# A change to a kernel

A Trainium2 kernel in Tile. Each change is traced through the code before it is run; then its result is given, and at the end why.

## The inputs

From the reference program:

~~~python
D_MODEL = 1024
BATCH = 1
SEQ = 1024
DEPTH = 1
D_MIX = D_MODEL
HEAD_DIM = 64
ATTN_WIDTH = D_MIX // 2
CONV_WIDTH = D_MIX - ATTN_WIDTH
N_HEADS = ATTN_WIDTH // HEAD_DIM
N_KV_HEADS = 2
GQA_GROUP = N_HEADS // N_KV_HEADS
KV_WIDTH = N_KV_HEADS * HEAD_DIM
N_CONV_GROUPS = CONV_WIDTH // HEAD_DIM
WINDOW = 128
CONV_K = 3
IN_WIDTH = ATTN_WIDTH + 2 * KV_WIDTH + 3 * CONV_WIDTH
N_KEYS = 128
N_EXPERTS = N_KEYS * N_KEYS
PEER_HEADS = 8
PEER_TOPK = 16
D_KEY = 256
D_HALF = D_KEY // 2
PEER_CHUNK = 128
EPS = 1e-6
NEG = -1e30
kernel_name = "hybrid_swa_sink_shortconv_peer_adaln"
_drawn_inputs = setup_inputs
def setup_inputs(seed: int = 0) -> dict:
    key = jax.random.key(seed)
    ks = jax.random.split(key, 20)
    D = D_MODEL
    f32 = jnp.float32
    return {
        "x": jax.random.normal(ks[0], (BATCH, SEQ, D), f32),
        "c": jax.random.normal(ks[1], (BATCH, D), f32),
        "w_ada": jax.random.normal(ks[2], (D, 6 * D), f32) * D ** -0.5,
        "b_ada": jax.random.normal(ks[3], (6 * D,), f32) * 0.02,
        "norm1_g": 1.0 + 0.02 * jax.random.normal(ks[4], (D,), f32),
        "w_in": jax.random.normal(ks[5], (D, IN_WIDTH), f32) * D ** -0.5,
        "b_in": jax.random.normal(ks[6], (IN_WIDTH,), f32) * 0.02,
        "attn_sinks": jax.random.normal(ks[7], (N_HEADS,), f32) * 0.5,
        "conv_w": jax.random.normal(ks[8], (CONV_K, CONV_WIDTH), f32) * CONV_K ** -0.5,
        "attn_out_g": 1.0 + 0.02 * jax.random.normal(ks[9], (ATTN_WIDTH,), f32),
        "conv_out_g": 1.0 + 0.02 * jax.random.normal(ks[10], (CONV_WIDTH,), f32),
        "w_out": jax.random.normal(ks[11], (D_MIX, D), f32) * D_MIX ** -0.5,
        "b_out": jax.random.normal(ks[12], (D,), f32) * 0.02,
        "norm2_g": 1.0 + 0.02 * jax.random.normal(ks[13], (D,), f32),
        "w_query": jax.random.normal(ks[14], (D, PEER_HEADS * D_KEY), f32) * D ** -0.5,
        "peer_keys1": jax.random.normal(ks[15], (PEER_HEADS, N_KEYS, D_HALF), f32) * D_HALF ** -0.5,
        "peer_keys2": jax.random.normal(ks[16], (PEER_HEADS, N_KEYS, D_HALF), f32) * D_HALF ** -0.5,
        "peer_u": jax.random.normal(ks[17], (N_EXPERTS, D), f32) * D ** -0.5,
        "peer_v": jax.random.normal(ks[18], (N_EXPERTS, D), f32) * PEER_HEADS ** -0.5,
        "final_g": 1.0 + 0.02 * jax.random.normal(ks[19], (D,), f32),
    }
def setup_inputs(seed=0):
    import zlib
    import numpy as np
    out = dict(_drawn_inputs(seed))
    spreads = {}
    factors = {'norm1_g': 2.99,
     'b_in': 2.671,
     'attn_sinks': 173.701,
     'attn_out_g': 14.636,
     'conv_out_g': 14.258,
     'b_out': 10.459,
     'norm2_g': 10.682,
     'final_g': 21.519}
    for name, (base, spread) in spreads.items():
        noise = np.random.default_rng([zlib.crc32(name.encode()), seed]).standard_normal(out[name].shape)
        drawn = base * np.exp(spread * noise) if base else spread * noise
        out[name] = __import__('jax').numpy.asarray(drawn.astype(out[name].dtype))
    for name, factor in factors.items():
        out[name] = (out[name] * factor).astype(out[name].dtype)
    return out
~~~

## The kernel

This version passes the check below. Parts that the changes do not touch are left out, as marked.

~~~python
from contextlib import ExitStack
import concourse.bass as bass
import concourse.tile as tile
from concourse import mybir
from concourse.masks import make_identity
from concourse._compat import with_exitstack
F32 = mybir.dt.float32
F32R = mybir.dt.float32r
BF16 = mybir.dt.bfloat16
I32 = mybir.dt.int32
U32 = mybir.dt.uint32
AF = mybir.ActivationFunctionType
ALU = mybir.AluOpType
PSUM = bass.MemoryType.PSUM
P = 128
T = 1024
D = 1024
NT = T // P
NC = D // P
NK = 128
# ... lines 21 to 36 stand in the diff
V_N2 = 74
V_MG = 82
V_CW = 90
V_C = 102
# ... lines 41 to 54 stand in the diff
    tc: tile.TileContext,
    x: bass.AP,
    vecs: bass.AP,
    w_ada: bass.AP,
    b_ada: bass.AP,
    w_in: bass.AP,
# ... lines 61 to 70 left out
):
    nc = tc.nc
    cst = ctx.enter_context(tc.tile_pool(name="cst", bufs=1))
    dr = ctx.enter_context(tc.tile_pool(name="dr", bufs=1, space=bass.MemoryType.DRAM))
# ... lines 75 to 92 left out
    hDH = cst.tile([P, NC, WD], F32R, name="hDH")
    hDL = cst.tile([P, NC, WD], F32R, name="hDL")
    x1_d = [dr.tile([P, D], F32, name=f"x1d{i}") for i in range(NT)]
    h2_d = {i: dr.tile([P, D], F32, name=f"h2d{i}") for i in SPARSE}
    a2_d = dr.tile([1, D], F32, name="a2_d")
    g2_d = dr.tile([1, D], F32, name="g2_d")
    s2_d = dr.tile([1, D], F32, name="s2_d")
    G_d = dr.tile([NTG, P, NK * TG], F32, name="G_d")
    idx = {}
    gates = {}
    def rms_rstd(srcs, dst, junk_pool, name):
        n = len(srcs)
        ss = cst.tile([P, n], F32, tag="ss", name=f"ss_{name}", bufs=2)
        for i, s in enumerate(srcs):
            junk = junk_pool.tile([P, D], BF16, tag="junk", name=f"junk_{name}{i}")
            nc.scalar.activation(junk, s, AF.Square, accum_out=ss[:, i : i + 1])
        rt = cst.tile([P, n], F32, tag="rt", name=f"rt_{name}", bufs=2)
        nc.scalar.activation(rt, ss, AF.Sqrt, scale=1.0 / D, bias=eps)
        nc.vector.reciprocal(dst, rt)
    def top16(vals, v, ix):
        nc.vector.max(v[:, 0:8], vals)
        nc.vector.max_index(ix[:, 0:8], v[:, 0:8], vals)
# ... lines 115 to 128 stand in the diff
        nc.gpsimd.memset(mask, 0.0)
        nc.gpsimd.affine_select(
            mask[:, :P], mask[:, :P], pattern=[[1, P]], compare_op=ALU.is_gt, fill=NEG, base=0, channel_multiplier=-1
        )
        nc.gpsimd.affine_select(
            mask[:, P:], mask[:, P:], pattern=[[-1, P]], compare_op=ALU.is_ge, fill=NEG, base=0, channel_multiplier=1
        )
        sel = fs.tile([P, 8, 16], F32, name="sel")
        nc.gpsimd.memset(sel, 0.0)
        for i in range(8):
            nc.gpsimd.memset(sel[0:64, i, 2 * i : 2 * i + 1], 1.0)
# ... lines 140 to 146 stand in the diff
        nc.gpsimd.iota(
            iotaA, pattern=[[1, 16], [0, 64]], base=0, channel_multiplier=0, allow_small_or_imprecise_dtypes=True
        )
        class Weights:
            def __init__(self, key):
                self.src = [(w_in, k) for k in range(18)] + [(w_out, k) for k in range(NC)]
                self.src += [(w_query, k) for k in range(16)]
                self.key, self.at, self.ready = key, 0, []
# ... lines 155 to 160 left out
                raw = fs.tile([P, NC, P], F32, tag="wraw", name=f"raw_{name}", bufs=2)
                nc.sync.dma_start(raw.rearrange("p c j -> p (c j)"), dram[k])
                H = fs.tile([P, NC, P], F32R, tag="wH", name=f"H_{name}", bufs=2)
# ... lines 164 to 173 left out
        class Front:
            def __init__(self, tiles, chunks, hH, hL, pool, key):
                self.tiles, self.hH, self.hL, self.fp, self.key = tiles, hH, hL, pool, key
                self.n = len(tiles)
# ... lines 178 to 183 stand in the diff
                return self.fp.tile([P, 512], F32, tag="s", name=name, bufs=4)
            def big(self, name):
                return self.fp.tile([P, 8 * self.W], F32, tag="big", name=name, bufs=2)
            def lin(self, name):
# ... lines 188 to 194 stand in the diff
                            nc.tensor.matmul(
                                ps[:, :w], wt[:, c, :], h[:, c, o : o + w], start=(k == 0), stop=(k == 3 * NC - 1)
                            )
                            k += 1
                    res.append((slice(o, o + w), ps[:, :w], a, n))
# ... lines 200 to 203 left out
            def norm_T(self, xb, rstd, A, sh, name):
                for i in range(self.n):
                    nc.vector.tensor_scalar(xb[:, i, :], xb[:, i, :], rstd[:, i : i + 1], None, op0=ALU.mult)
# ... lines 207 to 213 stand in the diff
                            )
                        nc.scalar.activation(
                            hf[:, o : o + w], pt[:, :w], AF.Identity, scale=A[:, c : c + 1], bias=sh[:, c : c + 1]
# ... lines 217 to 223 left out
            def att_scores(self, j, qo):
# ... lines 225 to 229 left out
                def small(tag):
                    return cst.tile([P, 8], F32, tag=tag, name=f"{tag}{i}", bufs=2)
                mx = small("mx")
# ... lines 233 to 239 stand in the diff
                                ps[:, jj * 256 : jj * 256 + wd],
                                qo[pr, 2 * m2 + jj, q0 : q0 + P],
# ... lines 242 to 274 left out
                for m2, kv, s in S:
                    for jj in range(2):
                        h = 4 * kv + 2 * m2 + jj
                        nc.vector.tensor_scalar(s[:, jj, lo:], s[:, jj, lo:], ri[:, h : h + 1], None, op0=ALU.mult)
# ... lines 279 to 289 stand in the diff
                                    m = 2 * m2 + jj
                                    nc.tensor.transpose(
                                        pt[:, m * P : (m + 1) * P], s[:, jj, half * P : (half + 1) * P], ident
                                    )
                        pT = self.fp.tile([P, 512], F32, tag="pT", name=f"pTs{i}_{kv}{half}", bufs=2)
# ... lines 295 to 303 left out
            def run(self, extra=None, dense=True, modulate1=None):
                key, fp, W, n = self.key, self.fp, self.W, self.n
                t0 = self.tiles[0]
                xb = self.load_x("xa")
                rstd1 = cst.tile([P, n], F32, tag="rstd1", name=f"rstd1_{key}")
                rms_rstd([xb[:, i, :] for i in range(n)], rstd1, fp, f"n1_{key}")
# ... lines 310 to 316 stand in the diff
                    bias = vec[:, V_BIN + blk : V_BIN + blk + 1]
# ... lines 318 to 324 stand in the diff
                        elif blk == B_K:
                            o = t0 * P + sl.start
# ... lines 327 to 333 stand in the diff
                                )
# ... lines 335 to 341 stand in the diff
                    for kind in range(3):
                        blk = 6 + 3 * cb + kind
                        if kind != 2:
                            if nxt < n and pend is None:
# ... lines 346 to 352 stand in the diff
                            for sl, ps, a, nn in res:
                                nc.scalar.activation(cc[:, sl], ps, AF.Identity, bias=bias)
                        elif kind == 1:
                            z = self.tmp(f"z{key}_{cb}")
# ... lines 357 to 369 left out
                        else:
                            for sl, ps, a, nn in res:
                                nc.vector.scalar_tensor_tensor(
                                    mixr[:, 4 + cb, sl], ps, bias, cv[:, sl], op0=ALU.add, op1=ALU.mult
                                )
                        if pend is not None:
                            self.att_out(pend[0], qo, pend[1])
# ... lines 377 to 387 stand in the diff
                    for (o, w, a, _), ps in zip(self.chunks, pss):
                        nc.tensor.matmul(ps[:16, :w], sel[:, m, :], sq[:, o : o + w], start=(m == 0), stop=(m == 7))
                for (o, w, a, _), ps in zip(self.chunks, pss):
                    nc.scalar.activation(hr[:, o : o + w], ps[:16, :w], AF.Sqrt, scale=1.0 / 64, bias=eps[:16, :])
                    nc.vector.reciprocal(hr[:, o : o + w], hr[:, o : o + w])
# ... lines 393 to 399 stand in the diff
                            mixr[:, m, o : o + w],
                            vec[:, V_MG + m : V_MG + m + 1],
                            pb[:, :w],
                            op0=ALU.mult,
# ... lines 404 to 420 stand in the diff
                            )
                        xs = x1[:, a : a + nn, m * P : (m + 1) * P]
# ... lines 423 to 429 stand in the diff
                    nc.sync.dma_start(x1_d[i], x1[:, j, :])
                self.norm_T(x1, rstd2, A2, acol[:, 24:32], "b")
                if not dense:
                    bc = self.big(f"bc{key}")
                    nc.sync.dma_start(bc[:, 0:D], a2_d[0].partition_broadcast(P))
                    nc.sync.dma_start(bc[:, D : 2 * D], s2_d[0].partition_broadcast(P))
                    for j, i in enumerate(self.tiles):
# ... lines 437 to 443 stand in the diff
                    nc.sync.dma_start(ky, keysT[hs])
# ... lines 445 to 454 stand in the diff
                                qq[:, (a + i) * P : (a + i + 1) * P],
                                ky,
# ... lines 457 to 461 left out
                    for j, i in enumerate(self.tiles):
                        if hs == 0:
                            tb[i] = sl_.tile([P, 2, 16, 8], BF16, tag="tb", name=f"tb{i}", bufs=ND)
                        if s == 0:
                            tvs[j] = sl_.tile([P, 2, 16], F32, tag=f"tv{j}", name=f"tv{i}_{h}", bufs=2)
                        ti = sl_.tile([P, 16], U32, tag="ti", name=f"ti{i}_{hs}", bufs=4)
                        top16(S[:, j * P : (j + 1) * P], tvs[j][:, s, :], ti)
# ... lines 469 to 475 stand in the diff
                scv[i] = sl_.tile([P, 8, 16], F32, tag="scv", name=f"scv{i}", bufs=ND)
                ci[i] = sl_.tile([P, 8, 16], U32, tag="ci", name=f"ci{i}", bufs=ND)
            cand = sl_.tile([P, 80], F32, tag="cand", name=f"cand{i}_{h}", bufs=2)
            v1, v2 = tv[:, 0, :], tv[:, 1, :]
            nc.vector.tensor_scalar(cand[:, 0:16], v2, v1[:, 0:1], None, op0=ALU.add)
            nc.vector.tensor_tensor(
# ... lines 482 to 484 left out
                op=ALU.add,
            )
            nc.vector.tensor_scalar(cand[:, 72:80], v1[:, 8:16], v2[:, 0:1], None, op0=ALU.add)
# ... lines 488 to 494 stand in the diff
            gsu = sl_.tile([P, 8], F32, tag="gs", name=f"gs{i}")
            nc.vector.tensor_reduce(gsu, g3, axis=mybir.AxisListType.X, op=ALU.add)
            nc.vector.reciprocal(gsu, gsu)
            gk = gt.rearrange("p (k h) -> p k h", h=8)
            nc.vector.tensor_tensor(gk, gk, gsu.unsqueeze(1).to_broadcast([P, 16, 8]), op=ALU.mult)
# ... lines 500 to 502 left out
            t0 = sl_.tile([P, P], U32, tag="t0", name=f"t0_{i}")
# ... lines 504 to 518 left out
            for s, cc in ((0, ca), (1, cb)):
                e = sl_.tile([P, P], F32, tag=f"e{s}", name=f"e{i}{s}", bufs=2)
                for q in range(2):
                    sl = slice(64 * q, 64 * q + 64)
# ... lines 523 to 530 left out
                    for m in (8, 4, 2):
                        nc.vector.tensor_tensor(eq[:, 0:m, :], eq[:, 0:m, :], eq[:, m : 2 * m, :], op=ALU.add)
                    nc.vector.tensor_tensor(e[:, sl], eq[:, 0, :], eq[:, 1, :], op=ALU.add)
                ef.append(e)
            return ef
# ... lines 536 to 542 stand in the diff
                    if kk == 0:
                        nc.vector.tensor_scalar(acc, w[:, 0, :], sc[:, 0:1], None, op0=ALU.mult)
                    else:
                        nc.vector.scalar_tensor_tensor(
                            acc, w[:, k, :], sc[:, kk : kk + 1], acc, op0=ALU.mult, op1=ALU.add
# ... lines 548 to 561 stand in the diff
        def modulate1(fp):
            for n in range(4):
                ada_col(n, ada_acc(fp, n))
            nc.vector.scalar_tensor_tensor(
                A1, acol[:, 8:16], 1.0, vec[:, V_N1 : V_N1 + NC], op0=ALU.add, op1=ALU.mult
            )
        def ada_rest(fp, n):
            acc = ada_acc(fp, n)
            hs = slice((n % 2) * 512, (n % 2) * 512 + 512)
            if n < 10:
                ada_col(n, acc)
# ... lines 573 to 583 stand in the diff
                nc.vector.scalar_tensor_tensor(r, r, 1.0, n2, op0=ALU.add, op1=ALU.mult)
                nc.sync.dma_start(a2_d[:, hs], r[0:1, :])
                if n == 9:
                    nc.vector.scalar_tensor_tensor(
# ... lines 588 to 600 stand in the diff
            gT = gg.tile([P, P], F32, tag="gT", name=f"gT{i}", bufs=2)
            nc.scalar.copy(eT.rearrange("p a b -> p (a b)"), pt[:, : 2 * P])
            nc.scalar.copy(gT, pt[:, 2 * P : 3 * P])
            tg0 = DENSE.index(i) * (P // TG)
            for tg in range(P // TG):
                stg = gg.tile([P, NK, TG], F32, tag="stg", name=f"stg{i}_{tg}")
                for q in range(TG // 4):
                    t0 = tg * TG + q * 4
                    oh2 = gg.tile([P, 4, NK], F32, tag="oh2", name=f"oh2_{i}_{t0}", bufs=2)
                    nc.vector.tensor_tensor(
                        oh2,
                        iota4.rearrange("p e t -> p t e"),
                        eT[:, 1, t0 : t0 + 4].unsqueeze(2).to_broadcast([P, 4, NK]),
                        op=ALU.is_equal,
                    )
                    oh1 = gg.tile([P, NK, 4], BF16, tag="oh1", name=f"oh1_{i}_{t0}", bufs=2)
                    nc.vector.tensor_tensor(
                        oh1, iota4, eT[:, 0, t0 : t0 + 4].unsqueeze(1).to_broadcast([P, NK, 4]), op=ALU.is_equal
                    )
                    og = gg.tile([P, 4, NK], F32, tag="og", name=f"og_{i}_{t0}", bufs=2)
                    nc.gpsimd.tensor_tensor(
                        og,
                        oh1.rearrange("p e t -> p t e"),
# ... lines 624 to 630 stand in the diff
                        )
                    nc.scalar.copy(
                        stg[:, :, q * 4 : q * 4 + 4].rearrange("p e t -> p t e"),
                        ps.rearrange("p (t e) -> p t e", t=4),
# ... lines 635 to 731 stand in the diff
        Gt = {}
        def load_G(k):
            g = dp.tile([P, NTG, CB * TG], F32, tag="G", name=f"Gb{k}", bufs=2)
            nc.sync.dma_start(
                g, G_d.rearrange("g p f -> p g f")[:, :, k * CB * TG : (k + 1) * CB * TG]
# ... lines 737 to 746 left out
        def load_V(b, hf):
            L = dp.tile([P, 512], F32R, tag="VL", name=f"VL{b}_{hf}", bufs=2 * CB)
            raw = dp.tile([P, 512], F32, tag="V", name=f"V{b}_{hf}", bufs=2)
            nc.sync.dma_start(raw, peer_v[b * P : (b + 1) * P, hf * 512 : hf * 512 + 512])
            H = dp.tile([P, 512], F32R, tag="VH", name=f"VH{b}_{hf}", bufs=2 * CB)
# ... lines 752 to 758 stand in the diff
                sl = slice(a * P, (a + n) * P)
                ps = ps_d.tile([P, 512], F32, tag="a", name=f"A{b}_{a}")
                k = 0
                for u, h in ((UH, hDH), (UH, hDL), (UL, hDH)):
                    for c in range(NC):
                        nc.tensor.matmul(
# ... lines 765 to 770 stand in the diff
                w3 = w.rearrange("p (g t) -> p g t", t=TG)
                nc.vector.tensor_tensor(w3, w3, g, op=ALU.mult)
                H = dp.tile([P, WD], F32R, tag="WH", name=f"WH{b}", bufs=CB + 1)
                nc.scalar.copy(H, w)
                L = dp.tile([P, WD], F32R, tag="WL", name=f"WL{b}", bufs=CB + 1)
                nc.vector.tensor_tensor(L, w, H.bitcast(F32), op=ALU.subtract)
                Wp[b] = (H, L)
            return post
        def V(k, hf, t):
            hs = slice(hf * 512, hf * 512 + 512)
            ts_ = slice(t * P, (t + 1) * P)
            ps = ps_v.tile([P, 512], F32, tag="v", name=f"V{k}_{hf}_{t}")
            n = 0
            for b in range(k * CB, (k + 1) * CB):
                WH, WL = Wp[b]
                VH, VL = Vp[b, hf]
                for w, v in ((WH, VH), (WH, VL), (WL, VH)):
                    nc.tensor.matmul(ps, w[:, ts_], v, start=(n == 0), stop=(n == 3 * CB - 1))
# ... lines 789 to 797 stand in the diff
        for k in range(nk):
            if k + 1 < nk:
                seq.append(("A", (k + 1) * CB))
            seq += [("V", k, hf, t) for hf in range(2) for t in range(ND)]
# ... lines 802 to 806 left out
        post = None
        for u in seq:
            if u[0] == "A":
                b = u[1]
                if b + 1 < NK:
# ... lines 812 to 818 stand in the diff
                    post()
                    post = None
                nxt, cost, nload = V(k, hf, t), 2.6, 1
            yield cost * 0.5
            if post is not None:
                post()
            post = nxt
            for _ in range(nload):
                if todo:
                    load_V(*todo.pop(0))
            if u[0] == "V" and t == ND - 1 and k + 1 < nk:
# ... lines 830 to 838 stand in the diff
    def cols(v):
        return v.reshape(-1, P).T
# ... lines 841 to 844 left out
        for base in (1280, 1792, 768):
# ... lines 846 to 851 left out
    vecs = np.concatenate(
# ... lines 853 to 862 left out
        axis=1,
# ... lines 864 to 899 left out
~~~

## The check

Each version is built for the chip and then run in the instruction-level simulator with its race detector on. The run must end, and the outputs must be finite and agree with the reference within bounds. A version can fail by a data race, a semaphore race, a deadlock, NaN or inf, wrong values, a read of memory that it has not written, or a refusal by the build. The simulator fills memory that was never written with NaN and refuses most reads of bytes that still belong to an earlier tile. Tile gives a tile its slot at its first write; tiles of one tag take their slots in the order in which the code first writes them, while other ready work may be reordered; a deadlock over slots is found when the kernel is built.

## Change 1, to the kernel above

~~~diff
--- before.py
+++ after.py
@@ -21,16 +21,18 @@
 EPS = 1e-6
 NEG = -1e30
 LOW = -3.0e38
-DENSE = [0, 1, 2, 3, 4]
+SPARSE = [0, 1, 2]
+DENSE = [3, 4, 5, 6, 7]
 DENSE_CH = [(0, 3), (3, 2)]
-SPARSE = [5, 6, 7]
-SPARSE_CH = [(0, 3)]
 ND = len(DENSE)
 WD = ND * P
 TG = 32
 NTG = WD // TG
 CB = 4
-SPREAD = 1.03
+SPREAD = 0.96
+RATE_F = 0.4
+RATE_G = 0.6
+ORDERED = {mybir.EngineType.PE, mybir.EngineType.DVE, mybir.EngineType.Activation, mybir.EngineType.Pool}
 V_BADA = 0
 V_BIN = 48
 V_N1 = 66
@@ -41,14 +43,19 @@
 V_BO = 110
 V_NCOL = 118
 B_K = 4
-def merge(*streams):
-    live = [[0.0, float(total), gen] for gen, total in streams]
-    while live:
-        s = min(live, key=lambda e: e[0] / e[1])
-        try:
-            s[0] += next(s[2])
-        except StopIteration:
-            live.remove(s)
+class Beside:
+    def __init__(self, gen):
+        self.gen, self.due, self.done = gen, 0.0, 0
+    def run(self, cost, rate):
+        self.due += cost * rate
+        while self.due >= 1.0 and self.gen is not None:
+            self.due -= 1.0
+            self.done += 1
+            if next(self.gen, None) is None:
+                self.gen = None
+    def rest(self):
+        while self.gen is not None:
+            self.run(1.0, 1.0)
 @with_exitstack
 def block_kernel(
     ctx: ExitStack,
@@ -115,14 +122,16 @@
         nc.vector.match_replace(vals, v[:, 0:8], vals, LOW)
         nc.vector.max(v[:, 8:16], vals)
         nc.vector.max_index(ix[:, 8:16], v[:, 8:16], vals)
+    gp = ctx.enter_context(tc.tile_pool(name="gp", bufs=6))
+    gs = ctx.enter_context(tc.tile_pool(name="gs", bufs=1))
     with ExitStack() as fctx:
         sl_ = fctx.enter_context(tc.tile_pool(name="sl", bufs=1))
-        fs_ctx = fctx.enter_context(ExitStack())
-        fs = fs_ctx.enter_context(tc.tile_pool(name="fs", bufs=1))
-        ps_a = fctx.enter_context(tc.tile_pool(name="ps_a", bufs=4, space=PSUM))
-        ps_t = fctx.enter_context(tc.tile_pool(name="ps_t", bufs=4, space=PSUM))
-        def bank(pool, name):
-            return pool.tile([P, 512], F32, tag="b", name=name)
+        fs = fctx.enter_context(tc.tile_pool(name="fs", bufs=1))
+        pctx = ExitStack()
+        ps_a = pctx.enter_context(tc.tile_pool(name="ps_a", bufs=4, space=PSUM))
+        ps_t = pctx.enter_context(tc.tile_pool(name="ps_t", bufs=4, space=PSUM))
+        def bank(which, name):
+            return (ps_a if which == "a" else ps_t).tile([P, 512], F32, tag="b", name=name)
         kT = fs.tile([P, T], F32, name="kT")
         vt = fs.tile([P, NT, P], F32, name="vt")
         mask = fs.tile([P, 2 * P], F32, name="mask")
@@ -140,7 +149,7 @@
             nc.gpsimd.memset(sel[64:128, i, 2 * i + 1 : 2 * i + 2], 1.0)
         selT = fs.tile([16, 8, P], F32, name="selT")
         for i in range(8):
-            pt = bank(ps_t, f"selT_ps{i}")
+            pt = bank("t", f"selT_ps{i}")
             nc.tensor.transpose(pt[:16, :P], sel[:, i, :], ident)
             nc.vector.tensor_copy(selT[:, i, :], pt[:16, :P])
         iotaA = sl_.tile([P, 16, 64], BF16, name="iotaA")
@@ -178,6 +187,7 @@
                 self.W = self.n * P
                 self.chunks = [(a * P, n * P, a, n) for a, n in chunks]
                 self.weights = Weights(key)
+                self.cost = sum(24 * (w / 2350.0 + 0.014) for _, w, _, _ in self.chunks)
             def tmp(self, name):
                 return self.fp.tile([P, self.W + 2], F32, tag="t", name=name, bufs=5)
             def sq(self, name):
@@ -188,7 +198,7 @@
                 H, L = self.weights.take()
                 res = []
                 for o, w, a, n in self.chunks:
-                    ps = bank(ps_a, f"lin_{self.key}{name}_{a}")
+                    ps = bank("a", f"lin_{self.key}{name}_{a}")
                     k = 0
                     for wt, h in ((H, self.hH), (H, self.hL), (L, self.hH)):
                         for c in range(NC):
@@ -207,7 +217,7 @@
                 for c in range(NC):
                     hf = self.tmp(f"hf_{self.key}{name}_{c}")[:, : self.W]
                     for o, w, a, n in self.chunks:
-                        pt = bank(ps_t, f"nT_{self.key}{name}_{c}_{a}")
+                        pt = bank("t", f"nT_{self.key}{name}_{c}_{a}")
                         for i in range(n):
                             nc.tensor.transpose(
                                 pt[:, i * P : (i + 1) * P], xb[:, a + i, c * P : (c + 1) * P], ident
@@ -233,7 +243,7 @@
                 S = []
                 for m2 in range(2):
                     for kv in range(2):
-                        ps = bank(ps_t, f"S{i}_{m2}{kv}")
+                        ps = bank("t", f"S{i}_{m2}{kv}")
                         pr = slice(64 * kv, 64 * kv + 64)
                         for jj in range(2):
                             nc.tensor.matmul(
@@ -279,11 +289,11 @@
                 return S
             def att_out(self, j, qo, S):
                 i = self.tiles[j]
-                po = bank(ps_a, f"po{i}")
+                po = bank("a", f"po{i}")
                 halves = (0, 1) if i > 0 else (1,)
                 for kv in range(2):
                     for half in halves:
-                        pt = bank(ps_t, f"pT{i}_{kv}{half}")
+                        pt = bank("t", f"pT{i}_{kv}{half}")
                         for m2, kv_, s in S:
                             if kv_ == kv:
                                 for jj in range(2):
@@ -310,7 +320,7 @@
                 if modulate1 is not None:
                     modulate1()
                 self.norm_T(xb, rstd1, A1, acol[:, 0:8], "a")
-                yield 1.0
+                yield 3.0
                 mixr = self.big(f"mixr{key}").rearrange("p (m t) -> p m t", m=8)
                 qo = mixr[:, 0:4, :]
                 for blk in range(6):
@@ -318,7 +328,7 @@
                     if blk == B_K + 1:
                         vT = self.tmp(f"vT{key}")
                     res = self.lin(f"in{blk}")
-                    yield 0.9
+                    yield 0.9 * self.cost
                     for sl, ps, a, nn in res:
                         if blk < 4:
                             nc.scalar.activation(mixr[:, blk, sl], ps, AF.Identity, bias=bias)
@@ -327,7 +337,7 @@
                             nc.scalar.activation(kT[:, o : o + nn * P], ps, AF.Identity, bias=bias)
                         else:
                             nc.scalar.activation(vT[:, sl], ps, AF.Identity, bias=bias)
-                            pt = bank(ps_t, f"vt{key}{a}")
+                            pt = bank("t", f"vt{key}{a}")
                             for i in range(nn):
                                 nc.tensor.transpose(
                                     pt[:, i * P : (i + 1) * P], vT[:, (a + i) * P : (a + i + 1) * P], ident
@@ -335,7 +345,7 @@
                             nc.scalar.copy(
                                 vt[:, t0 + a : t0 + a + nn, :].rearrange("p a b -> p (a b)"), pt[:, : nn * P]
                             )
-                    yield 0.1
+                    yield 0.1 * self.cost
                 pend = None
                 nxt = 0
                 for cb in range(4):
@@ -346,7 +356,7 @@
                                 pend = (nxt, self.att_scores(nxt, qo))
                                 nxt += 1
                         res = self.lin(f"in{blk}")
-                        yield 0.9
+                        yield 0.9 * self.cost
                         bias = vec[:, V_BIN + blk : V_BIN + blk + 1]
                         if kind == 0:
                             cc = self.tmp(f"cc{key}_{cb}")
@@ -377,11 +387,11 @@
                             pend = None
                         if extra:
                             extra.pop(0)()
-                        yield 0.1
+                        yield 0.1 * self.cost
                 while extra:
                     extra.pop(0)()
                 hr = fp.tile([16, W], F32, tag="hr", name=f"hr{key}")
-                pss = [bank(ps_a, f"hss{key}{a}") for _, _, a, _ in self.chunks]
+                pss = [bank("a", f"hss{key}{a}") for _, _, a, _ in self.chunks]
                 for m in range(8):
                     sq = self.tmp(f"sq{key}_{m}")[:, :W]
                     nc.scalar.activation(sq, mixr[:, m, :], AF.Square)
@@ -393,7 +403,7 @@
                 for m in range(8):
                     hf = self.tmp(f"mf{key}_{m}")[:, :W]
                     for o, w, a, _ in self.chunks:
-                        pb = bank(ps_t, f"hb{key}_{m}_{a}")
+                        pb = bank("t", f"hb{key}_{m}_{a}")
                         nc.tensor.matmul(pb[:, :w], selT[:, m, :], hr[:, o : o + w], start=True, stop=True)
                         nc.vector.scalar_tensor_tensor(
                             hf[:, o : o + w],
@@ -404,17 +414,17 @@
                             op1=ALU.mult,
                         )
                     self.put(m, hf)
-                yield 1.0
+                yield 3.0
                 x1 = self.load_x("x1")
                 for m in range(NC):
                     o = self.tmp(f"os{key}_{m}")
                     res = self.lin(f"o{m}")
-                    yield 0.9
+                    yield 0.9 * self.cost
                     for sl, ps, a, nn in res:
                         nc.scalar.activation(
                             o[:, sl], ps, AF.Identity, scale=acol[:, 16 + m : 17 + m], bias=gb[:, m : m + 1]
                         )
-                        pt = bank(ps_t, f"oT{key}_{m}_{a}")
+                        pt = bank("t", f"oT{key}_{m}_{a}")
                         for i in range(nn):
                             nc.tensor.transpose(
                                 pt[:, i * P : (i + 1) * P], o[:, (a + i) * P : (a + i + 1) * P], ident
@@ -423,7 +433,7 @@
                         nc.vector.tensor_tensor(
                             xs, xs, pt[:, : nn * P].rearrange("p (a b) -> p a b", b=P), op=ALU.add
                         )
-                    yield 0.1
+                    yield 0.1 * self.cost
                 rstd2 = cst.tile([P, n], F32, tag="rstd2", name=f"rstd2_{key}")
                 rms_rstd([x1[:, i, :] for i in range(n)], rstd2, fp, f"n2_{key}")
                 for j, i in enumerate(self.tiles):
@@ -437,7 +447,7 @@
                         nc.vector.tensor_tensor(x1[:, j, :], x1[:, j, :], bc[:, 0:D], op=ALU.mult)
                         nc.vector.tensor_tensor(x1[:, j, :], x1[:, j, :], bc[:, D : 2 * D], op=ALU.add)
                         nc.sync.dma_start(h2_d[i], x1[:, j, :])
-                yield 1.0
+                yield 3.0
                 tvs = {}
                 for hs in range(16):
                     ky = fs.tile([P, P], F32, tag="key", name=f"key{key}_{hs}", bufs=3)
@@ -445,10 +455,10 @@
                     qq = self.tmp(f"qqs{key}_{hs}")
                     S = self.tmp(f"Sk{key}_{hs}")
                     res = self.lin(f"q{hs}")
-                    yield 0.9
+                    yield 0.9 * self.cost
                     for sl, ps, a, nn in res:
                         nc.scalar.copy(qq[:, sl], ps)
-                        pk = bank(ps_t, f"pk{key}_{hs}_{a}")
+                        pk = bank("t", f"pk{key}_{hs}_{a}")
                         for i in range(nn):
                             nc.tensor.matmul(
                                 pk[:, i * P : (i + 1) * P],
@@ -469,7 +479,7 @@
                         nc.gpsimd.tensor_copy(tb[i][:, s, :, h], ti)
                         if s == 1:
                             pairs_head(i, h, tvs[j])
-                    yield 0.1
+                    yield 0.1 * self.cost
         scv, ci, tb = {}, {}, {}
         def pairs_head(i, h, tv):
             if h == 0:
@@ -488,7 +498,10 @@
             top16(cand, scv[i][:, h, :], ci[i][:, h, :])
         def select(i):
             sc_ = scv[i]
-            gt = cst.tile([P, P], F32, tag="gates", name=f"gates{i}", bufs=len(SPARSE))
+            if i in SPARSE:
+                gt = cst.tile([P, P], F32, tag="gates", name=f"gates{i}", bufs=len(SPARSE))
+            else:
+                gt = sl_.tile([P, P], F32, tag="gatesd", name=f"gates{i}", bufs=2)
             g3 = gt.rearrange("p (k h) -> p h k", h=8)
             nc.vector.tensor_tensor(g3, sc_, sc_[:, :, 0:1].to_broadcast([P, 8, 16]), op=ALU.subtract)
             nc.scalar.activation(gt, gt, AF.Exp)
@@ -536,7 +549,7 @@
         def ada_acc(fp, n):
             acc = fp.tile([P, 512], F32, tag="adaacc", name=f"adaacc{n}", bufs=2)
             for q in range(4):
-                w = fp.tile([P, 2, 512], F32, tag="wada", name=f"wada{n}_{q}", bufs=4)
+                w = gp.tile([P, D], F32, tag="row", name=f"wada{n}_{q}").rearrange("p (k f) -> p k f", k=2)
                 nc.sync.dma_start(w, w_ada[n, :, 2 * q : 2 * q + 2, :])
                 for k in range(2):
                     kk = 2 * q + k
@@ -548,14 +561,14 @@
                         )
             return acc
         def ada_col(n, acc):
-            pt = bank(ps_t, f"ada_c{n}")
+            pt = bank("t", f"ada_c{n}")
             for j in range(4):
                 nc.tensor.matmul(pt[:, j : j + 1], acc[:, j * P : (j + 1) * P], ones[:, 0:1], start=True, stop=True)
             nc.vector.tensor_add(
                 acol[:, 4 * n : 4 * n + 4], pt[:, 0:4], vec[:, V_BADA + 4 * n : V_BADA + 4 * n + 4]
             )
         def ada_row(fp, n, acc, dst):
-            pb = bank(ps_t, f"ada_b{n}")
+            pb = bank("t", f"ada_b{n}")
             nc.tensor.matmul(pb, ones, acc, start=True, stop=True)
             nc.sync.dma_start(dst, b_ada[n * 512 : n * 512 + 512].partition_broadcast(P))
             nc.vector.tensor_add(dst, dst, pb)
@@ -573,11 +586,11 @@
             if n == 5:
                 nc.vector.tensor_mul(gb, acol[:, 16:24], vec[:, V_BO : V_BO + NC])
             elif n in (6, 7):
-                r = fp.tile([P, 512], F32, tag="adar", name=f"adar{n}")
+                r = gp.tile([P, D], F32, tag="row", name=f"adar{n}")[:, :512]
                 ada_row(fp, n, acc, r)
                 nc.sync.dma_start(s2_d[:, hs], r[0:1, :])
             elif n in (8, 9):
-                r = fp.tile([P, 512], F32, tag="adar", name=f"adar{n}")
+                r = gp.tile([P, D], F32, tag="row", name=f"adar{n}")[:, :512]
                 ada_row(fp, n, acc, r)
                 n2 = fp.tile([P, 512], F32, tag="adaacc", name=f"n2_{n}", bufs=2)
                 nc.sync.dma_start(n2, norm2_g[hs].partition_broadcast(P))
@@ -588,13 +601,16 @@
                         A2, acol[:, 32:40], 1.0, vec[:, V_N2 : V_N2 + NC], op0=ALU.add, op1=ALU.mult
                     )
             elif n >= 10:
-                r = fp.tile([P, 512], F32, tag="adar", name=f"adar{n}")
+                r = gp.tile([P, D], F32, tag="row", name=f"adar{n}")[:, :512]
                 ada_row(fp, n, acc, r)
                 nc.sync.dma_start(g2_d[:, hs], r[0:1, :])
-        def dense_gates(gg, i):
+        def dense_gates(gg, tiles):
+            for i in tiles:
+                yield from dense_gates1(gg, i)
+        def dense_gates1(gg, i):
             e1, e2 = select(i)
             yield 10.0
-            pt = bank(ps_t, f"eT{i}")
+            pt = bank("t", f"eT{i}")
             for k, s in enumerate((e1, e2, gates[i])):
                 nc.tensor.transpose(pt[:, k * P : (k + 1) * P], s, ident)
             eT = gg.tile([P, 2, P], BF16, tag="eT", name=f"eT{i}", bufs=2)
@@ -624,7 +640,7 @@
                         gT[:, t0 : t0 + 4].unsqueeze(2).to_broadcast([P, 4, NK]),
                         op=ALU.mult,
                     )
-                    ps = bank(ps_t, f"G{i}_{t0}")
+                    ps = bank("t", f"G{i}_{t0}")
                     for k in range(4):
                         nc.tensor.matmul(
                             ps[:, k * NK : (k + 1) * NK], oh2[:, k, :], og[:, k, :], start=True, stop=True
@@ -635,97 +651,110 @@
                     )
                     yield 1.2
                 nc.sync.dma_start(G_d[tg0 + tg], stg.rearrange("p e t -> p (e t)"))
+        def row(name):
+            return gp.tile([P, D], F32, tag="row", name=name)
+        def finish(i, acc):
+            xr = row(f"xr{i}")
+            nc.sync.dma_start(xr, x1_d[i])
+            fg = row(f"fg{i}")
+            nc.sync.dma_start(fg, final_g.partition_broadcast(P))
+            y = row(f"y{i}")
+            nc.sync.dma_start(y, g2_d[0].partition_broadcast(P))
+            nc.vector.tensor_tensor(y, acc, y, op=ALU.mult)
+            nc.vector.tensor_tensor(y, y, xr, op=ALU.add)
+            r = cst.tile([P, 1], F32, tag="rf", name=f"rf{i}", bufs=2)
+            rms_rstd([y], r, gs, f"f{i}")
+            nc.vector.scalar_tensor_tensor(y, y, r, fg, op0=ALU.mult, op1=ALU.mult)
+            nc.sync.dma_start(out[i * P : (i + 1) * P, :], y)
+        def sparse_experts():
+            CH = 8
+            for i in SPARSE:
+                hs = row(f"hs{i}")
+                nc.sync.dma_start(hs, h2_d[i])
+                h2 = ps_g.tile([P, D], F32, tag="h2", name=f"h2_{i}")
+                nc.scalar.copy(h2, hs)
+                acc = ps_g.tile([P, D], F32, tag="acc", name=f"acc{i}")
+                av = gs.tile([P, P], F32, tag="av", name=f"av{i}", bufs=2)
+                wv = gs.tile([P, P], F32, tag="wv", name=f"wv{i}", bufs=2)
+                def gather(src, j, name):
+                    t = row(name)
+                    nc.gpsimd.indirect_dma_start(
+                        out=t,
+                        out_offset=None,
+                        in_=src,
+                        in_offset=bass.IndirectOffsetOnAxis(ap=idx[i][:, j : j + 1], axis=0),
+                    )
+                    return t
+                def dot(j):
+                    u = gather(peer_u, j, f"u{i}_{j}")
+                    nc.vector.scalar_tensor_tensor(u, u, 1.0, h2, op0=ALU.mult, op1=ALU.mult, accum_out=av[:, j : j + 1])
+                def mac(j):
+                    v = gather(peer_v, j, f"v{i}_{j}")
+                    if j == 0:
+                        nc.vector.tensor_scalar(acc, v, wv[:, 0:1], None, op0=ALU.mult)
+                    else:
+                        nc.vector.scalar_tensor_tensor(acc, v, wv[:, j : j + 1], acc, op0=ALU.mult, op1=ALU.add)
+                nch = P // CH
+                for ch in range(nch + 1):
+                    for q in range(CH):
+                        if ch < nch:
+                            dot(ch * CH + q)
+                            yield 1.0
+                    for q in range(CH):
+                        s = slice(ch * CH, ch * CH + CH)
+                        if ch < nch and q == min(2, CH - 2):
+                            nc.scalar.activation(wv[:, s], av[:, s], AF.Gelu)
+                        if ch < nch and q == CH - 1:
+                            nc.vector.tensor_tensor(wv[:, s], wv[:, s], gates[i][:, s], op=ALU.mult)
+                        if ch > 0:
+                            mac((ch - 1) * CH + q)
+                            yield 1.0
+                finish(i, acc)
+        WS = len(SPARSE) * P
         with tc.tile_pool(name="f0", bufs=1) as f0:
+            hSH = f0.tile([P, NC, WS], F32R, name="hSH")
+            hSL = f0.tile([P, NC, WS], F32R, name="hSL")
             rest = [lambda n=n: ada_rest(f0, n) for n in range(4, 12)]
-            fr = Front(DENSE, DENSE_CH, hDH, hDL, f0, "d")
-            for _ in fr.run(extra=rest, modulate1=lambda: modulate1(f0)):
+            fr = Front(SPARSE, [(0, len(SPARSE))], hSH, hSL, f0, "s")
+            for _ in fr.run(extra=rest, modulate1=lambda: modulate1(f0), dense=False):
                 pass
-        with tc.tile_pool(name="f1", bufs=1) as f1, tc.tile_pool(name="gg", bufs=1) as gg:
-            WS = len(SPARSE) * P
-            hSH = f1.tile([P, NC, WS], F32R, name="hSH")
-            hSL = f1.tile([P, NC, WS], F32R, name="hSL")
-            iota4 = gg.tile([P, NK, 4], BF16, name="iota4")
-            nc.gpsimd.iota(
-                iota4, pattern=[[1, NK], [0, 4]], base=0, channel_multiplier=0, allow_small_or_imprecise_dtypes=True
-            )
-            fr = Front(SPARSE, SPARSE_CH, hSH, hSL, f1, "s")
-            def all_gates():
-                for i in DENSE:
-                    yield from dense_gates(gg, i)
-            merge((fr.run(dense=False), 45.0), (all_gates(), ND * (10 + 32 * 1.2)))
-        fs_ctx.close()
+        pctx.close()
+        ps_g = ctx.enter_context(tc.tile_pool(name="ps_g", bufs=1, space=PSUM))
+        pctx = ExitStack()
+        ps_a = pctx.enter_context(tc.tile_pool(name="ps_a2", bufs=2, space=PSUM))
+        ps_t = pctx.enter_context(tc.tile_pool(name="ps_t2", bufs=2, space=PSUM))
         for i in SPARSE:
             e1, e2 = select(i)
             ix = cst.tile([P, P], I32, tag="idx", name=f"idx{i}", bufs=len(SPARSE))
             nc.vector.scalar_tensor_tensor(ix, e1, 128.0, e2, op0=ALU.mult, op1=ALU.add)
             idx[i] = ix
-    gp = ctx.enter_context(tc.tile_pool(name="gp", bufs=6))
-    gs = ctx.enter_context(tc.tile_pool(name="gs", bufs=1))
+        gather = Beside(sparse_experts())
+        gates_of = Beside(iter(()))
+        for q, (a, n) in enumerate(DENSE_CH):
+            sl = slice(a * P, (a + n) * P)
+            tiles = DENSE[a : a + n]
+            if q == 1:
+                gg = fctx.enter_context(tc.tile_pool(name="gg", bufs=1))
+                iota4 = gg.tile([P, NK, 4], BF16, name="iota4")
+                nc.gpsimd.iota(
+                    iota4, pattern=[[1, NK], [0, 4]], base=0, channel_multiplier=0, allow_small_or_imprecise_dtypes=True
+                )
+                gates_of = Beside(dense_gates(gg, prev))
+            prev = tiles
+            with tc.tile_pool(name=f"f{q + 1}", bufs=1) as fq:
+                fr = Front(tiles, [(0, n)], hDH[:, :, sl], hDL[:, :, sl], fq, f"d{q}")
+                for cost in fr.run():
+                    gates_of.run(cost, RATE_G)
+                    gather.run(cost, RATE_F)
+            gates_of.rest()
+        for cost in dense_gates(gg, prev):
+            pass
+        pctx.close()
     dp = ctx.enter_context(tc.tile_pool(name="dp", bufs=1))
     ps_d = ctx.enter_context(tc.tile_pool(name="ps_d", bufs=2, space=PSUM))
     ps_v = ctx.enter_context(tc.tile_pool(name="ps_v", bufs=2, space=PSUM))
-    ps_g = ctx.enter_context(tc.tile_pool(name="ps_g", bufs=1, space=PSUM))
-    def row(name):
-        return gp.tile([P, D], F32, tag="row", name=name)
-    def finish(i, acc):
-        xr = row(f"xr{i}")
-        nc.sync.dma_start(xr, x1_d[i])
-        fg = row(f"fg{i}")
-        nc.sync.dma_start(fg, final_g.partition_broadcast(P))
-        y = row(f"y{i}")
-        nc.sync.dma_start(y, g2_d[0].partition_broadcast(P))
-        nc.vector.tensor_tensor(y, acc, y, op=ALU.mult)
-        nc.vector.tensor_tensor(y, y, xr, op=ALU.add)
-        r = cst.tile([P, 1], F32, tag="rf", name=f"rf{i}", bufs=2)
-        rms_rstd([y], r, gs, f"f{i}")
-        nc.vector.scalar_tensor_tensor(y, y, r, fg, op0=ALU.mult, op1=ALU.mult)
-        nc.sync.dma_start(out[i * P : (i + 1) * P, :], y)
-    def sparse_experts():
-        CH = 8
-        for i in SPARSE:
-            hs = row(f"hs{i}")
-            nc.sync.dma_start(hs, h2_d[i])
-            h2 = ps_g.tile([P, D], F32, tag="h2", name=f"h2_{i}")
-            nc.scalar.copy(h2, hs)
-            acc = ps_g.tile([P, D], F32, tag="acc", name=f"acc{i}")
-            av = gs.tile([P, P], F32, tag="av", name=f"av{i}", bufs=2)
-            wv = gs.tile([P, P], F32, tag="wv", name=f"wv{i}", bufs=2)
-            def gather(src, j, name):
-                t = row(name)
-                nc.gpsimd.indirect_dma_start(
-                    out=t,
-                    out_offset=None,
-                    in_=src,
-                    in_offset=bass.IndirectOffsetOnAxis(ap=idx[i][:, j : j + 1], axis=0),
-                )
-                return t
-            def dots(ch):
-                for j in range(ch * CH, ch * CH + CH):
-                    u = gather(peer_u, j, f"u{i}_{j}")
-                    nc.vector.scalar_tensor_tensor(
-                        u, u, 1.0, h2, op0=ALU.mult, op1=ALU.mult, accum_out=av[:, j : j + 1]
-                    )
-                    yield 1.0
-                s = slice(ch * CH, ch * CH + CH)
-                nc.scalar.activation(wv[:, s], av[:, s], AF.Gelu)
-                nc.gpsimd.tensor_tensor(wv[:, s], wv[:, s], gates[i][:, s], op=ALU.mult)
-            def macs(ch):
-                for j in range(ch * CH, ch * CH + CH):
-                    v = gather(peer_v, j, f"v{i}_{j}")
-                    if j == 0:
-                        nc.vector.tensor_scalar(acc, v, wv[:, 0:1], None, op0=ALU.mult)
-                    else:
-                        nc.vector.scalar_tensor_tensor(acc, v, wv[:, j : j + 1], acc, op0=ALU.mult, op1=ALU.add)
-                    yield 1.0
-            nch = P // CH
-            for ch in range(nch + 1):
-                if ch < nch:
-                    yield from dots(ch)
-                if ch > 0:
-                    yield from macs(ch - 1)
-            finish(i, acc)
+    acc_d = dp.tile([P, ND, D], F32, name="acc_d")
     def dense_experts():
-        acc = dp.tile([P, ND, D], F32, name="acc_d")
         Up = {}
         Wp = {}
         Vp = {}
@@ -752,7 +781,7 @@
             nc.scalar.copy(H, raw)
             nc.gpsimd.tensor_tensor(L, raw, H.bitcast(F32), op=ALU.subtract)
             Vp[b, hf] = (H, L)
-        def A(b):
+        def A(b, before):
             UH, UL = Up.pop(b)
             w = dp.tile([P, WD], F32, tag="W", name=f"W{b}", bufs=2)
             for a, n in DENSE_CH:
@@ -765,6 +794,8 @@
                             ps[:, : n * P], u[:, c, :], h[:, c, sl], start=(k == 0), stop=(k == 3 * NC - 1)
                         )
                         k += 1
+                if a == 0 and before is not None:
+                    before()
                 nc.scalar.activation(w[:, sl], ps[:, : n * P], AF.Gelu)
             def post():
                 g = Gt[b // CB][:, :, (b % CB) * TG : (b % CB + 1) * TG]
@@ -789,9 +820,9 @@
                     n += 1
             def post():
                 if k == 0:
-                    nc.vector.tensor_copy(acc[:, t, hs], ps)
+                    nc.vector.tensor_copy(acc_d[:, t, hs], ps)
                 else:
-                    nc.vector.tensor_tensor(acc[:, t, hs], acc[:, t, hs], ps, op=ALU.add)
+                    nc.vector.tensor_tensor(acc_d[:, t, hs], acc_d[:, t, hs], ps, op=ALU.add)
             return post
         nk = NK // CB
         seq = [("A", b) for b in range(CB)]
@@ -812,7 +843,8 @@
                     load_U(b + 1)
                 if b % CB == 1 and b // CB + 1 < nk:
                     load_G(b // CB + 1)
-                nxt, cost, nload = A(b), 7.3, 2
+                nxt, cost, nload = A(b, post), 7.3, 2
+                post = None
             else:
                 _, k, hf, t = u
                 if (k + 1) * CB - 1 not in Wp:
@@ -830,9 +862,14 @@
                 todo += [(b, hf) for b in range((k + 1) * CB, (k + 2) * CB)]
             yield cost * 0.5
         post()
+    left = len(SPARSE) * 256 - gather.done
+    total = NK * (7.3 + 2.6 * 2 * ND / CB) * SPREAD
+    with tc.manual_schedule(engines=ORDERED):
+        for cost in dense_experts():
+            gather.run(cost, left / total)
+        gather.rest()
         for t, i in enumerate(DENSE):
-            finish(i, acc[:, t, :])
-    merge((dense_experts(), NK * (7.3 + 2.6 * 2 * ND / CB)), (sparse_experts(), 256.0 * len(SPARSE) * SPREAD))
+            finish(i, acc_d[:, t, :])
 def _layout(inp):
     import numpy as np
     a = {k: np.asarray(v) for k, v in inp.items()}
~~~

### Trace

1. Hunks in order.
 - Constants: `SPARSE = [0, 1, 2]`, `DENSE = [3, 4, 5, 6, 7]`, rates, `ORDERED`.
 - `merge` becomes `Beside`.
 - `gp` (tag "row", 6 slots) and `gs` open before the front. `bank` takes a letter; `ps_a`/`ps_t` live in `pctx`.
 - Front: `cost`, new yield values, renamed bank calls.
 - `select`: dense gates go to `sl_` tag "gatesd", 2 slots.
 - `ada_*`: "wada" and "adar" tiles become "row" tiles.
 - `dense_gates` takes a list of tiles.
 - `row`, `finish`, `sparse_experts` move up. Gelu and the gate product move into the second loop, the product from Pool to DVE.
 - Fronts: sparse in f0, then two dense fronts on slices of hDH/hDL, with gathers and gates beside them. PSUM is re-pooled.
 - `A(b, before)`; `acc_d` hoisted; expert phase under `manual_schedule`.

2. Tile order. Attention of tile i reads K and V of tile i-1. The fronts run 0-2, 3-5, 6-7, and `o = t0 * P + sl.start` puts keys in kT at columns 0, 384 and 768. Does tile 3 find tile 2's keys? kT and vt lie in `fs`, which lasts until fctx closes, and tile 2's keys come from the first front. Closed.

3. Modulation. Does the sparse front read a2_d, s2_d, gb or A2 before they are written? `rest` holds n = 4..11, popped one per step of the 12 conv steps, with `while extra` after. gb (n=5) comes before the output projection. A2 (n=9) comes before `norm_T(x1, rstd2, A2, ...)`, and a2_d/s2_d before `bc` is loaded. g2_d (n=10, 11) comes before any `finish`. The `bc` tile has 8*384 = 3072 columns against 2048 used.

4. "row" slots in the adaLN part. One call takes four w tiles, each consumed by two DVE operations, then r. The seventh tile waits for the first, whose readers are earlier code. `r` is a [:, :512] view, and `r[0:1, :]` is 512 values for `s2_d[:, hs]`. The rearranged w is [128, 2, 512], the shape of `w_ada[n, :, 2*q : 2*q+2, :]`. In adaacc, acc and n2 fill two slots, and the next acc waits on reads coded earlier.

5. PSUM sums. First front: 4 + 4 = 8 banks. After `pctx.close()`, ps_g holds h2 and acc, each 1024 fp32 = 4 KiB = 2 banks, so 4; ps_a2 and ps_t2 add 2 + 2, making 8. Later ps_d 2 + ps_v 2 + ps_g 4 = 8. The Trainium skill gives 8 banks of 2 KiB. Closing order is ps_t2, ps_a2, with ps_g beneath, so nesting holds. `bank` reads the rebound names at call time.

6. Can two banks per pool deadlock? Dense fronts have one chunk `[(0, n)]`, so `lin` holds one "a" bank across `yield 0.9 * self.cost`. At that yield gates take only "t" banks and gathers only ps_g. `po` is taken after res is consumed, and `pss` is now one bank. Each "t" bank of the gates is copied out before the generator's next yield: `eT` by two `scalar.copy`, `G` by one. The evacuation of the S banks lies in omitted lines; the printed `S` list carries separate `s` tiles.

7. Slots of tb, scv, ci: 5 each for 8 tiles. Tiles 0-4 fill them; tile 5 needs tile 0 released, tile 6 tile 1, tile 7 tile 2. `for i in SPARSE: e1, e2 = select(i)` stands before the dense fronts, so those last reads are earlier code. "gatesd" has 2 slots, and each gate tile ends at its transpose to `eT`. Sparse gates and idx have 3 slots for 3 tiles.

8. `sparse_experts` by hand. ch=0: dots 0-7 write av[:, 0:8]; second loop q=2 does Gelu into wv[:, 0:8], q=7 multiplies by gates; no mac. ch=1: dots 8-15, macs 0-7 read wv[:, 0:8], finished in the previous pass; q=2 and q=7 produce wv[:, 8:16]. ch=16: only macs 120-127. No column is read before it is written. The DVE product is SBUF by SBUF. `dot` and `mac` each have only one tensor input in PSUM.

9. Generators. `next(self.gen, None) is None` ends only on exhaustion, since yields are positive floats. `Beside(iter(()))` ends at its first step. At q=1 `dense_gates(gg, prev)` binds [3, 4, 5] before `prev = tiles`; the closing loop does [6, 7]. iota4 is written before either. tg0 = index*4 covers 0..16 of 20 groups.

10. hDH slices: `sl` is 0:384 then 384:640, exactly tiles 3-5 and 6-7 in DENSE order, and A reads the same DENSE_CH. `put` is partly omitted; the printed `h[:, c, o : o + w]` indexes a slice equally well.

11. Space. Pool nesting is gp, gs, sl, fs, f0; later gg then f2: last in, first out. f0 now has W=384 beside hSH/hSL (24 KiB), gp (24 KiB) and gs (4 KiB). The former f1 with gg had the same W=384 and hS, plus about 29 KiB of gg. Net growth there is gp 24 + gs 4 + adaacc 4 + gatesd 1 - gg 29, about 4 KiB. The absolute total cannot be formed, as lines of cst, wL and sl are omitted. This stays open as a small risk.

12. Ordered region. With PE, DVE, ACT and Pool in code order, a deadlock needs an instruction waiting for a later one. ps_d: A(b+1) chunk 0 takes A(b) chunk 0's slot, freed by an earlier Gelu. W (2): w(b) waits for post(b-2), emitted inside A(b-1) or the following V. V n+1 needs ps_v of V n-1, whose post is emitted after V n's matmuls. load_G(k+1) at b = 4k+1 needs G(k-1), last read by post of A(4k-1), emitted inside A(4k). VL/VH (8): todo for a half is filled after its last V.

13. WH (5): WH4 is free. WH5 needs V(0) over; A4 precedes the V units, and the rest of the A units lie in omitted lines. CB + 1 slots match one unit ahead. Gathers on Pool wait for row slots whose DVE readers are earlier. U's slot count is omitted; load_U(b+1) is coded before A(b).

14. Post handling. A3's post is run inside A4, so Wp[3] exists at V(0, ...); at the last k `(k + 1) * CB - 1 not in Wp` runs the pending post. `post = None` after A prevents a second run, then `post = nxt`. The last unit is a V, so the final `post()` is callable. In A(b), a `before()` that is the post of an A unit reads the previous w, a different slot from the current one.

15. Weighing. No certain fault appears. The riskiest new access is the ordered Pool gather into a "row" slot, closed by `dot`/`mac` consuming each row at once in code order. Remaining doubts are the SBUF total (step 11) and slot counts in omitted lines (step 13). The forecast is a pass.

Verdict before the run: it passes the check (chance of passing: 72 in 100).

### Result

The version passed the check.

## Why change 1 passed

A near version deadlocked:

~~~text
DeadlockException: Deadlock detected!
Tile keyd1_3_8841 (needed by I-8842, InstDMACopy from kernel.py::454) is waiting for a slot of tag 'key' of pool 'fs' (bufs=3); all of that tag's slots are held by keyd1_0_8576, keyd1_1_8663, keyd1_2_8756.
Tile gates3_6445 (needed by I-6446, InstTensorTensor from kernel.py::503) is waiting for a slot of tag 'gates' of pool 'cst' (bufs=3); all of that tag's slots are held by gates0_3148, gates1_3204, gates2_3260.
Tile H_d1_9_7175 (needed by I-7177, InstTensorCopy from kernel.py::174) is waiting for a slot of tag 'wH' of pool 'fs' (bufs=2); all of that tag's slots are held by H_d1_7_6939, H_d1_8_7085.
[cut]
~~~

From that version to this one:

~~~diff
--- before.py
+++ after.py
@@ -499,5 +499,8 @@
         def select(i):
             sc_ = scv[i]
-            gt = cst.tile([P, P], F32, tag="gates", name=f"gates{i}", bufs=len(SPARSE))
+            if i in SPARSE:
+                gt = cst.tile([P, P], F32, tag="gates", name=f"gates{i}", bufs=len(SPARSE))
+            else:
+                gt = sl_.tile([P, P], F32, tag="gatesd", name=f"gates{i}", bufs=2)
             g3 = gt.rearrange("p (k h) -> p h k", h=8)
             nc.vector.tensor_tensor(g3, sc_, sc_[:, :, 0:1].to_broadcast([P, 8, 16]), op=ALU.subtract)
@@ -584,9 +587,9 @@
                 nc.vector.tensor_mul(gb, acol[:, 16:24], vec[:, V_BO : V_BO + NC])
             elif n in (6, 7):
-                r = fp.tile([P, 512], F32, tag="adar", name=f"adar{n}")
+                r = gp.tile([P, D], F32, tag="row", name=f"adar{n}")[:, :512]
                 ada_row(fp, n, acc, r)
                 nc.sync.dma_start(s2_d[:, hs], r[0:1, :])
             elif n in (8, 9):
-                r = fp.tile([P, 512], F32, tag="adar", name=f"adar{n}")
+                r = gp.tile([P, D], F32, tag="row", name=f"adar{n}")[:, :512]
                 ada_row(fp, n, acc, r)
                 n2 = fp.tile([P, 512], F32, tag="adaacc", name=f"n2_{n}", bufs=2)
@@ -599,5 +602,5 @@
                     )
             elif n >= 10:
-                r = fp.tile([P, 512], F32, tag="adar", name=f"adar{n}")
+                r = gp.tile([P, D], F32, tag="row", name=f"adar{n}")[:, :512]
                 ada_row(fp, n, acc, r)
                 nc.sync.dma_start(g2_d[:, hs], r[0:1, :])
~~~

The easiest place to break is the gate tiles' lifetime. `select` now runs for SPARSE first, and gates0 to gates2 stay live until `sparse_experts` does its last `gates[i][:, s]` product. For tile 0 that product comes after 247 generator steps.

Before the expert loop, the two dense fronts yield costs of about 188 and 133. At `RATE_F = 0.4` that is about 75 and 53 gather steps, 128 in all. So all three sparse gate tiles are still held when `dense_gates` calls `select(3)`.

The near version put every gate tile in tag "gates" with `bufs=len(SPARSE)`, which is 3. Its message says just that: gates3 waits while gates0, gates1 and gates2 hold all slots.

The likely ring, since the message is cut: gates0's last reader sits in the `manual_schedule` region, in DVE order behind expert work that needs `G_d`, and `G_d` needs gates3. The key and wH waits look like backlog.

The line that keeps it right is `gt = sl_.tile([P, P], F32, tag="gatesd", ... bufs=2)`, whose tiles end at the transpose in `dense_gates1`. The rule, slots of one tag shared until released, is in the message and the code.

In the kernel before the change, dense selects came first and freed their slots, and the sparse ones came last. The "adar" edits are not shown to matter.

On a chip. No chip run of this version is shown, and a pass in the simulator leaves that open.

The trace in hindsight. Step 7 comes closest: it lists both gate tags, "Sparse gates and idx have 3 slots for 3 tiles" and two "gatesd" slots. It never asks how long the sparse gates live, so the 128 against 247 steps that make the split necessary are not worked out. Steps 12 and 13 rested partly on left-out lines: the place of the A units among the V units, and U's slot count. Step 12's "emitted inside A(4k)" is shown only where A4 follows A3. The pass settles, for the build and simulator, step 11's open space total and step 13's slot doubts.

To carry over. When phases are reordered so that a tag's tiles live into a later phase, check whether tiles of that tag first written in between need one of the held slots, counting interleaved generator steps to find each last read.
